# A change to a kernel

A Trainium2 kernel in raw Bass for eight cores. Each change is traced through the code before it is run; then its result is given, and at the end why.

## The inputs

From the reference program:

~~~python
D_MODEL = 1024
BATCH = 8
SEQ = 2048
DEPTH = 2
N_MIXERS = 2
HEAD_DIM = 64
HEADS_PER_GROUP = 5
DIL_WINDOWS = (128, 512, 2048)
DIL_RATES = (1, 4, 16)
N_GROUPS = len(DIL_RATES)
N_ATTN_HEADS = N_GROUPS * HEADS_PER_GROUP
ATTN_WIDTH = N_ATTN_HEADS * HEAD_DIM
BLOCK = 64
ROPE_THETA = 10000.0
CONV_WIDTH = 3
D_FF = 4 * D_MODEL
EPS = 1e-6
NEG_INF = -1e30
kernel_name = "hybrid_dilated_attn_shortconv_encoder"
def setup_inputs(seed: int = 0) -> dict:
    key = jax.random.key(seed)
    ks = jax.random.split(key, 20)
    f32 = jnp.float32
    def dense(k, fi, fo):
        return jax.random.normal(k, (fi, fo), f32) * fi ** -0.5
    def gain(k, n):
        return 1.0 + 0.02 * jax.random.normal(k, (n,), f32)
    return {
        "x": jax.random.normal(ks[0], (BATCH, SEQ, D_MODEL), f32),
        "l0_norm_mix": gain(ks[1], D_MODEL),
        "l0_w_qkv": dense(ks[2], D_MODEL, 3 * ATTN_WIDTH),
        "l0_q_norm": gain(ks[3], HEAD_DIM),
        "l0_k_norm": gain(ks[4], HEAD_DIM),
        "l0_w_o": dense(ks[5], ATTN_WIDTH, D_MODEL),
        "l0_norm_mlp": gain(ks[6], D_MODEL),
        "l0_w_up": dense(ks[7], D_MODEL, D_FF),
        "l0_w_down": dense(ks[8], D_FF, D_MODEL),
        "l1_norm_mix": gain(ks[9], D_MODEL),
        "l1_w_in": dense(ks[10], D_MODEL, 3 * D_MODEL),
        "l1_conv_w": jax.random.normal(ks[11], (CONV_WIDTH, D_MODEL), f32) * CONV_WIDTH ** -0.5,
        "l1_w_out": dense(ks[12], D_MODEL, D_MODEL),
        "l1_norm_mlp": gain(ks[13], D_MODEL),
        "l1_w_up": dense(ks[14], D_MODEL, D_FF),
        "l1_w_down": dense(ks[15], D_FF, D_MODEL),
        "final_norm": gain(ks[16], D_MODEL),
    }
~~~

## The kernel

This version passes the check below. Parts that the changes do not touch are left out, as marked.

~~~python
from contextlib import ExitStack
import numpy as np
import concourse.bass as bass
import concourse.mybir as mybir
from concourse.bass_utils import run_bass_kernel_spmd
F32 = mybir.dt.float32
BF16 = mybir.dt.bfloat16
AF = mybir.ActivationFunctionType
ALU = mybir.AluOpType
T = 2048
EPS = 1e-6
DILS = (1, 4, 16)
C_ON, C_O1, C_SEL, C_MB, C_M16, NCST = 0, 128, 256, 512, 1280, 1408
S_GN, S_GQ, S_CW, S_EPS, NSM = 0, 40, 44, 68, 70
U_HT, U_X, U_W, U_OT, U_V, U_DT, U_C = 0, 16384, 49152, 65536, 81920, 97280, 101376
U_SM = U_C + NCST
U_NB = U_SM + 192
U_RS = U_NB + 2048
U_END = 106416
A_E = U_W + 10752
A_B = (A_E + 12288, A_E + 16384, A_E + 20480, A_E + 36864)
H_E = A_E + 24576
CELL = 64
UNITS = [(0, 0), (1, 0), (2, 0), (2, 1), (1, 1), (0, 1)]
PMU = 5
FILL = 'v11 v10 p1 v20 v21 p2 p3 p4 p5 p6 p7'.split()
AHEAD = [0, 0, 0, 1, 1, 0, 0, 4]
PRI_P = [-1100, 300, 900, 3300, 4300, 4650, 6300, 6650]
PRI_R = [-150, 300, 1300, 2300, 3300, 4300, 6300, 6300]
PRI_V = [0, 800, 1310]
PRI_F = [5600, 7900]
PEB = [7]
PS_BASE = 1 << 20
class _Op:
    __slots__ = ("sbuf", "alts", "eng", "fn", "cost", "chan", "fill", "nbytes", "deps", "idx", "pri",
                 "pos", "sig", "sig_idx", "succ", "nwait", "ready", "start", "done", "waits")
class Prog:
    ENGS = ("pe", "act", "dve", "pool", "sp")
    def __init__(self):
        self.ops = []
        self.writer = {}
        self.readers = {}
        self.pri = 0.0
    @staticmethod
    def cells(rngs):
        for (half, lo, hi) in rngs:
            step = CELL if lo < PS_BASE else 1
            a, b = lo // step, (hi - 1) // step
            for h in ((0, 1) if half == 2 else (half,)):
                for c in range(a, b + 1):
                    yield (h, c) if lo < PS_BASE else (h + 4, c)
    def op(self, eng, fn, reads, writes, cost, chan=None, fill=None, nbytes=0):
        o = _Op()
        o.alts = eng if isinstance(eng, list) else [(eng, fn, cost)]
        o.eng, o.fn, o.cost = o.alts[0]
        o.chan, o.fill, o.nbytes = chan, fill, nbytes
        o.idx = len(self.ops)
        o.pri = self.pri
        o.sig = False
        deps = set()
        pe = o.eng == "pe"
        o.sbuf = all(r[1] < PS_BASE for r in reads)
        rc = list(self.cells(reads))
        wc = list(self.cells(writes))
        for c in rc:
            w = self.writer.get(c)
            if w is not None:
                deps.add(w)
            if c[0] >= 4 and not pe:
                deps.update(self.readers.get(c, ()))
        for c in wc:
            w = self.writer.get(c)
            if w is not None:
                deps.add(w)
            deps.update(self.readers.get(c, ()))
        for c in rc:
            self.readers.setdefault(c, set()).add(o)
        for c in wc:
            self.writer[c] = o
            self.readers[c] = set()
        deps.discard(o)
        if chan is not None:
            same = [d for d in deps if d.chan == chan and d.fill == fill]
            for d in same:
                deps.discard(d)
                deps |= d.deps
        o.deps = deps
        self.ops.append(o)
        return o
    LAT_PE, LAT_X, DMA_BW = 0.45, 0.2, 225e3
    def schedule(self):
        for o in self.ops:
            o.succ = []
            o.nwait = len(o.deps)
            o.ready = 0.0
        for o in self.ops:
            for d in o.deps:
                d.succ.append(o)
        avail = {e: set() for e in self.ENGS}
        def release(o):
            for a in o.alts:
                avail[a[0]].add(o)
        for o in self.ops:
            if o.nwait == 0:
                release(o)
        free = {e: 0.0 for e in self.ENGS}
        both = {"dve": 0.0, "pool": 0.0}
        hist, h0, full = [], 0, True
        qfree = {"sp": 0.0, "pool": 0.0, "act": 0.0}
        order = []
        n = len(self.ops)
        while len(order) < n:
            best = None
            for e in self.ENGS:
                m = min((o.ready for o in avail[e]), default=None)
                if m is None:
                    continue
                t = max(free[e], m)
                if best is None or t < best[0]:
                    best = (t, e)
            t, e = best
            pick = None
            for o in avail[e]:
                if o.ready <= t and (pick is None or (o.pri, o.idx) < (pick.pri, pick.idx)):
                    pick = o
            o = pick
            for a in o.alts:
                avail[a[0]].discard(o)
                if a[0] == e:
                    alt = a
            o.eng, o.fn, o.cost = alt
            if o.sbuf and e in both and o.chan is None:
                left = max(0.0, both["pool" if e == "dve" else "dve"] - t)
                o.cost += min(0.75 * left, 3 * o.cost) if e == "dve" else 0.25 * min(o.cost, left)
                both[e] = t + o.cost
            if e == "pe":
                while h0 < len(hist) and hist[h0][1] < t - 4:
                    h0 += 1
                load = sum(min(b, t) - max(a, t - 4) for a, b in hist[h0:]) / 4
                if full and load < 0.5 and t > 25:
                    full = False
                elif load > 0.93:
                    full = True
                if not full:
                    o.cost *= 2
                hist.append((t, t + o.cost))
            free[e] = t + o.cost
            if o.chan is not None:
                other = "pool" if e == "sp" else "sp"
                s = max(t + o.cost + 1.2, qfree[e])
                dur = o.nbytes / self.DMA_BW
                qfree[e] = s + dur + min(dur, max(0.0, qfree[other] - s))
                o.done = qfree[e] + 1.2
            else:
                o.done = t + o.cost
            o.start = t
            order.append(o)
            for s in o.succ:
                lat = 0.0
                if o.chan is None:
# ... lines 161 to 164 left out
                s.ready = max(s.ready, o.done + lat)
                s.nwait -= 1
                if s.nwait == 0:
                    release(s)
        self.order = order
        self.est = max(o.done for o in order)
    def emit(self, nc, stack):
# ... lines 172 to 183 left out
        for o in self.order:
            k = know[o.eng]
            need = {}
            for d in o.deps:
# ... lines 188 to 195 left out
                elif v == need[key][0]:
                    need[key][1].append(d)
            o.waits = []
            items = sorted(need.items(), key=lambda kv: -max(d.done for d in kv[1][1]))
            for key, (v, ds) in items:
                if k.get(key, -1) >= v:
                    continue
                k[key] = v
                o.waits.append((key, v, ds[0]))
                if key[0] == "e":
                    ds[0].sig = True
# ... lines 207 to 218 left out
        for e in self.ENGS:
            sems[("e", e)] = stack.enter_context(nc.semaphore("s_" + e))
        for c in count:
            sems[("c", c)] = stack.enter_context(nc.semaphore("c_" + c))
        block = stack.enter_context(nc.Block())
        chan_eng = {o.chan: o.eng for o in self.order if o.chan is not None}
        def run_stream(ename, eng):
            for o in streams[ename]:
                for key, v, d in o.waits:
                    eng.wait_ge(sems[key], 16 * v if key[0] == "c" else d.sig_idx)
                inst = o.fn(eng)
                if o.chan is not None:
                    inst.then_inc(sems[("c", o.chan)], 16)
                elif o.sig:
                    inst.then_inc(sems[("e", ename)], 1)
            for c, n in count.items():
                if chan_eng[c] == ename and know[ename].get(("c", c), 0) < n:
                    eng.wait_ge(sems[("c", c)], 16 * n)
# ... lines 237 to 241 left out
class _Ring:
    def __init__(self, ids):
        self.ids = list(ids)
        self.i = 0
    def next(self):
        b = self.ids[self.i % len(self.ids)]
        self.i += 1
        return b
class Buf:
    def __init__(self, arena, off, n, f32=False):
        assert off % 2 == 0 and off + n <= U_END, (off, n)
        self.off, self.n, self.f32 = off, n, f32
        self.ap = arena[:, off:off + n]
        if f32:
            self.ap = self.ap.bitcast(F32)
    def r(self, lo=0, hi=None, half=2):
        k = 2 if self.f32 else 1
        return (half, self.off + k * lo, self.off + (self.n if hi is None else k * hi))
def build_nc():
    nc = bass.Bass("TRN2", target_bir_lowering=False)
    def din(name, shape):
        return nc.dram_tensor(name, list(shape), F32, kind="ExternalInput").ap()
# ... lines 264 to 277 left out
    scr_d = nc.dram_tensor("scr", [2, 2, 4096], BF16, kind="Internal").ap()
    out_d = nc.dram_tensor("outT", [1024, T], F32, kind="ExternalOutput").ap()
    xv = xT_d.rearrange("(c p) t -> p c t", p=128)
    ov = out_d.rearrange("(c p) t -> p c t", p=128)
    with ExitStack() as st:
        arena = st.enter_context(nc.sbuf_tensor("arena", [128, U_END], BF16))
        psum = st.enter_context(nc.psum_tensor("psum", [128, 4096], F32))
        def B(off, n, f32=False):
            return Buf(arena, off, n, f32)
        def PS(b, lo=0, hi=512, rows=slice(0, 128)):
            return psum[rows, b * 512 + lo:b * 512 + hi]
        def PR(b, half=2, nb=1):
            return (half, PS_BASE + b, PS_BASE + b + nb)
        p = Prog()
        def c_act(n, src_psum=True):
            return 0.16 + 0.00083 * n if src_psum else 0.18 + 0.00089 * n
        def c_dve(n, fast):
            return 0.15 + 0.00053 * n if fast else 0.16 + 0.00104 * n
        def MMS(mms, R, W, scale=1.0):
            cost = 0.0
            for m in mms:
                nn = 1
                for s in m[2].shape[1:]:
                    nn *= s
                cost += max(nn, 100) / 2400.0 + 0.0015
            mms = list(mms)
            def fn(e):
                for (o, l, r, s0, s1) in mms:
                    i = e.matmul(o, lhsT=l, rhs=r, start=s0, stop=s1, skip_group_check=True)
                return i
            return p.op("pe", fn, R, W, cost * scale)
        def ACT(out, in_, func, R, W, n, scale=None, bias=None, ps=True):
            kw = {}
            if scale is not None:
                kw["scale"] = scale
            if bias is not None:
                kw["bias"] = bias
            return p.op("act", lambda e: e.activation(out=out, in_=in_, func=func, **kw), R, W,
                        c_act(n, ps) + (0.09 if scale is not None and not isinstance(scale, float) else 0))
        def TT(eng, out, in0, in1, op, R, W, n, fast=False):
            cost = c_dve(n, fast) if eng == "dve" else 0.35 + 0.002 * n
            return p.op(eng, lambda e: e.tensor_tensor(out=out, in0=in0, in1=in1, op=op), R, W, cost)
        def STT(out, in0, scalar, in1, op0, op1, R, W, n):
            return p.op("dve", lambda e: e.scalar_tensor_tensor(out=out, in0=in0, scalar=scalar, in1=in1,
                                                                op0=op0, op1=op1), R, W, c_dve(n, False) + 0.06)
        def CP(out, in_, R, W, n, engs=("act", "dve"), more=0.0):
            alts = []
            for e_ in engs:
                if e_ == "act":
                    alts.append(("act", lambda e: e.copy(out=out, in_=in_), c_act(n) + more))
                else:
                    alts.append((e_, lambda e: e.tensor_copy(out=out, in_=in_), c_dve(n, False) + more))
            return p.op(alts, None, R, W, None)
        def DMA(eng, out, in_, R, W, chan, fill, nbytes):
            return p.op(eng, lambda e: e.dma_start(out=out, in_=in_), R, W,
                        1.3 if eng == "sp" else 1.0, chan=chan, fill=fill, nbytes=nbytes)
        fills = {}
        def nfill(chan):
            fills[chan] = fills.get(chan, -1) + 1
            return fills[chan]
# ... lines 338 to 356 left out
        X = [[B(o + 1024 * i, 1024, True) for (o, k) in pt for i in range(k)] for pt in xparts]
        Wq = [B(U_W + 2048 * i, 2048) for i in range(3)]
        Wv = [B(U_W + 8704 + 2560 * i, 2560) for i in range(3)]
        Pb = [B(U_NB, 1024), B(U_NB + 1024, 1024), B(U_W + 6144, 1024), B(U_W + 7168, 1024)]
        oT = [B(U_OT + 2048 * u, 2048) for u in range(8)]
        Vb = [B(U_V + 5120 * g, 5120) for g in range(3)]
        dtots = [B(U_DT, 4096, True), B(U_HT + 12288, 4096, True)]
        cosf = B(U_DT, 4096, True)
        sinf = B(U_V + 10240, 4096, True)
        slots = [B(U_W + 4096 * i, 4096) for i in range(4)]
        onesN = cst.ap[:, C_ON:C_ON + 128]
        ones1 = cst.ap[:, C_O1:C_O1 + 128]
        CR1, CRS, CRM = cst.r(0, C_SEL), cst.r(C_SEL, C_MB), cst.r(C_MB, NCST)
        eps_ap = sm.ap[:, S_EPS:S_EPS + 1]
        def h_ap(kc, lo, n):
            return hT.ap[:, kc * 2048 + lo:kc * 2048 + lo + n]
        def h_r(kc, lo, n):
            return hT.r(kc * 2048 + lo, kc * 2048 + lo + n)
        def h_all(lo, n):
            return [h_r(kc, lo, n) for kc in range(8)]
        def xs(tt, c, lo, n):
            b = X[tt][c]
            return b.ap[:, lo:lo + n], b.r(lo, lo + n)
        def load_w(buf, dview, kc, cols_, chan, after=None):
            o = buf.ap[:, 0:kc * cols_].rearrange("p (c f) -> p c f", c=kc)
            d = DMA("pool", o, dview.rearrange("(c p) f -> p c f", p=128), [], [buf.r(0, kc * cols_)],
                    chan, nfill(chan), 128 * kc * cols_ * 4)
            if after is not None:
                d.deps.add(after)
            return o
# ... lines 387 to 409 left out
        def sq_at(gidx, c, c0, n):
            if gidx < 4:
                return h_ap(c, c0, n), h_r(c, c0, n)
            lo = n * c + 4096 * (c0 // 512 % 2)
            return hT.ap[:, lo:lo + n], hT.r(lo, lo + n)
        def norm_tile(gidx, src, c0, n, bank, out_fn, pool=False, on_pe=True, after=0):
            if not on_pe:
                square_sum(gidx, src, c0, n, bank)
            for c in range(8 if on_pe else 0):
                xa, xr = src(c)
                o, r_ = sq_at(gidx, c, c0, n)
                alts = [("act", lambda e, o=o, i=xa: e.activation(out=o, in_=i, func=AF.Square), c_act(n, False)),
                        ("dve", lambda e, o=o, i=xa: e.tensor_tensor(out=o, in0=i, in1=i, op=ALU.mult),
                         c_dve(n, False))]
                if pool:
                    alts.append(("pool", alts[1][1], 0.2 + 0.0019 * n))
                p.op(alts, None, [xr], [r_], None)
                MMS([(PS(bank, 0, n), onesN, o, c == 0, c == 7)], [CR1, r_], [PR(bank)])
            nb_ = (nrt[gidx] if gidx else nrs)[ni[0] % 2]
            ni[0] += 1
            rs = nb_.ap[:, 0:n]
            ACT(rs, PS(bank, 0, n), AF.Ln, [PR(bank), sm.r()], [nb_.r(0, n)], n, bias=eps_ap)
            ACT(rs, rs, AF.Exp, [nb_.r(0, n)], [nb_.r(0, n)], n, scale=-0.5, ps=False)
            p.pri += after
            for c in (0, 1, 4, 5, 2, 3, 6, 7):
                out_fn(gidx, c, c0, n, src(c), nb_)
            p.pri -= after
        def norm_to_hT(gidx, c, c0, n, src, nb_):
            STT(h_ap(c, c0, n), src[0], sm.ap[:, S_GN + gidx * 8 + c:S_GN + gidx * 8 + c + 1],
                nb_.ap[:, 0:n], ALU.mult, ALU.mult, [src[1], sm.r(), nb_.r(0, n)], [h_r(c, c0, n)], n)
        wq_ap = {}
        wv_ap = {}
        def load_wq(u):
            if u < 7:
                wq_ap[u] = load_w(Wq[u % 3], wqk_d[u], 8, 256, "wq%d" % (u % 3))
            else:
                wq_ap[u] = load_w(Wq[u % 3], wqk7_d, 8, 128, "wq%d" % (u % 3))
        def load_wv(g):
            wv_ap[g] = load_w(Wv[g], wv_d[g], 8, 320, "wv%d" % g)
        def load_x_chunk(tt):
            xb = Xin[tt]
            for hf in range(2):
                o = arena[:, xb[0].off + hf * 4096:xb[0].off + (hf + 1) * 4096].bitcast(F32)
                DMA("pool", o.rearrange("p (c t) -> p c t", c=4), xv[:, 4 * hf:4 * hf + 4, tt * 512:(tt + 1) * 512],
                    [], [xb[c].r() for c in range(4 * hf, 4 * hf + 4)], "xi%d" % (2 * tt + hf), 0, 1 << 20)
        p.pri = -1000
# ... lines 456 to 472 left out
        pp = _Ring([0, 1])
        def proj(u, whichs, tt, ring=None):
            W = wq_ap[u]
            rw = raws[u % 2]
            bs = [(w, (ring or pp).next()) for w in whichs]
            for ks in ([(kc,) for kc in range(8)] if len(bs) > 1 else [range(8)]):
                MMS([(PS(b), W[:, kc, 128 * w:128 * w + 128], h_ap(kc, tt * 512, 512), kc == 0, kc == 7)
                     for w, b in bs for kc in ks],
                    [Wq[u % 3].r()] + [h_r(kc, tt * 512, 512) for kc in ks], [PR(b) for w, b in bs])
            for w, b in bs:
                lo = 2048 * w + tt * 512
                CP(rw.ap[:, lo:lo + 512], PS(b), [PR(b)], [rw.r(lo, lo + 512)], 512)
# ... lines 485 to 526 left out
        rope_end = {}
        def rope_b(u, which, dst, rows=None):
            c0, c1 = 2048 * which, 2048 * which + 2048
            cs = slice(c0, c1)
# ... lines 531 to 542 left out
        def key_tile(g, kt):
            D = DILS[g]
            nb = 16 // D
            t0 = (kt // nb) + D * 128 * (kt % nb)
            return lambda a: a[:, t0:t0 + 127 * D + 1:D] if D > 1 else a[:, t0:t0 + 128]
        def vproj(g, kt, ring=None):
            W = wv_ap[g]
            sel = key_tile(g, kt)
            b = (ring or pp).next()
            rr = h_all(kt * 128, 128) if g == 0 else h_all(512 * (kt % 4), 512) if g == 1 else [hT.r()]
            MMS([(PS(b, 0, 320), sel(h_ap(kc, 0, 2048)), W[:, kc, :], kc == 0, kc == 7) for kc in range(8)],
                [Wv[g].r()] + rr, [PR(b)])
            CP(Vb[g].ap[:, kt * 320:(kt + 1) * 320], PS(b, 0, 320), [PR(b)],
               [Vb[g].r(kt * 320, (kt + 1) * 320)], 320)
        pP = _Ring(range(4))
        pS = _Ring([2, 4])
        pO = (6, 7)
        def mask_ap(off, dims):
            base = cst.ap[:, off:off + 1]
            return bass.AP(tensor=base.tensor, offset=base.offset, ap=[list(base.ap[0])] + dims)
        def attention(u, g, lanes, first, dtot, rings):
            D = DILS[g]
            nl = len(lanes)
            ncol = 128 if D == 16 else 256
            per = (512 if nl == 2 else 1024) // ncol
            def hs(h):
                return slice(64 * h, 64 * h + 64)
            nb = 16 // D
            wq = min(256, 128 * nb)
            def qsel(kt):
                r, b = kt // nb, kt % nb
                q0 = min(max(128 * b - 64, 0), 128 * nb - wq)
                t0 = r + D * q0
                return q0, (lambda a: a[:, t0:t0 + (wq - 1) * D + 1:D] if D > 1 else a[:, t0:t0 + wq])
            def contrib(kt, q0):
                if D == 16:
                    return [(kt // 4, (kt % 4) * 128, 0, 128)]
                if D == 4:
                    return [(kt // 4, q0, 0, 256)]
                out = []
                for B_ in range(q0 // 512, (q0 + 255) // 512 + 1):
                    lo, hi = max(q0, 512 * B_), min(q0 + 256, 512 * B_ + 512)
                    out.append((B_, lo - 512 * B_, lo - q0, hi - lo))
                return out
            need = {}
            for kt in range(16):
                for (B_, _, _, _) in contrib(kt, qsel(kt)[0]):
                    need[B_] = kt
            bo, bd = rings[0]
            cur = [0, True]
            late = []
            def out_mms(P, parts):
                nonlocal bo, bd
                B_, new = cur
                fin = need[B_] == parts[-1][1]
                mms = []
                for q, (i, kt, oc0, pc0, nn) in enumerate(parts):
                    st0, st1 = new and q == 0, fin and q == len(parts) - 1
                    for kind in range(2):
                        for l, (h, slot, qb, kb) in enumerate(lanes):
                            col = (l * 512 if nl == 2 else 0) + i * ncol
                            pa = P.ap[:, col + pc0:col + pc0 + nn]
                            if kind == 0:
                                mms.append((PS(bo, oc0, oc0 + nn, rows=hs(h)),
                                            Vb[g].ap[:, kt * 320 + slot * 64:kt * 320 + slot * 64 + 64],
                                            pa, st0, st1))
                            elif nl == 2:
                                mms.append((PS(bd, oc0, oc0 + nn, rows=hs(h)), ones1[:, 0:64], pa, st0, st1))
                            else:
                                mms.append((PS(bd, oc0, oc0 + nn), ones1, pa, st0, st1))
                wr = [PR(bo), PR(bd)] if nl == 2 else [PR(bo, lanes[0][0]), PR(bd)]
                MMS(mms, [P.r(), CR1] + [Vb[g].r(kt * 320, (kt + 1) * 320) for (_, kt, _, _, _) in parts], wr, 0.8)
                cur[1] = False
                if fin:
                    evacuate(B_)
                    cur[:] = [B_ + 1, True]
                    bo, bd = rings[(B_ + 1) % len(rings)]
            def evacuate(B_):
                rng = (0, 2048)
                bv = lambda a: a
                if D == 16:
                    tv = lambda a: a.rearrange("p (j s) -> p j s", s=16)[:, :, 4 * B_:4 * B_ + 4]
                    bv = lambda a: a.rearrange("p (s j) -> p j s", s=4)
                elif D == 4:
                    tv = lambda a: a[:, B_:B_ + 511 * 4 + 1:4]
                else:
                    tv = lambda a: a[:, 512 * B_:512 * B_ + 512]
                    rng = (512 * B_, 512 * B_ + 512)
                rows, half = (slice(0, 128), 2) if nl == 2 else (hs(lanes[0][0]), lanes[0][0])
                more = 0.0 if D == 1 else 0.7
                CP(tv(oT[u].ap[rows]), bv(PS(bo, rows=rows)), [PR(bo, half)], [oT[u].r(*rng, half=half)], 512, more=more)
                if first:
                    CP(tv(dtot.ap), bv(PS(bd)), [PR(bd)], [dtot.r(*rng)], 512, more=more / 2)
                else:
                    TT("dve", tv(dtot.ap), tv(dtot.ap), bv(PS(bd)), ALU.add,
                       [PR(bd), dtot.r(*rng)], [dtot.r(*rng)], 512)
            m0 = C_MB
            last = nb - 1
            on_pe = u >= PMU
            for s in range(16 // per):
                kts = list(range(s * per, (s + 1) * per))
                mms = []
                rd = []
                sb = pS.next()
                kinds = [0 if (k % (last + 1)) == 0 else (2 if (k % (last + 1)) == last else 1) for k in kts]
                for q in range(2 if on_pe else 0):
# ... lines 649 to 668 left out
                P = Pb[pP.next()]
# ... lines 670 to 695 left out
                by_block = {}
                for i, kt in enumerate(kts):
                    for (B_, oc0, pc0, nn) in contrib(kt, qsel(kt)[0]):
                        by_block.setdefault(B_, []).append((i, kt, oc0, pc0, nn))
                late += [(B_, P, by_block[B_]) for B_ in sorted(by_block)]
                while late:
                    now = [x for x in late if x[0] == cur[0]]
                    if not now:
                        break
                    late = [x for x in late if x[0] != cur[0]]
                    for (_, P_, parts) in now:
                        out_mms(P_, parts)
                yield
        def finalize(units, lo, n, dtot):
            a, r_ = dtot.ap[:, lo:lo + n], dtot.r(lo, lo + n)
            ACT(a, a, AF.Ln, [r_], [r_], n, ps=False)
            ACT(a, a, AF.Exp, [r_], [r_], n, scale=-1.0, ps=False)
            for u in units:
                rows, half = (slice(0, 64), 0) if u == 7 else (slice(0, 128), 2)
                o = oT[u].ap[rows, lo:lo + n]
                rr = oT[u].r(lo, lo + n, half)
                TT("dve", o, o, dtot.ap[rows, lo:lo + n], ALU.mult, [rr, dtot.r(lo, lo + n, half)], [rr], n)
        start_ring = _Ring(range(6))
        for tt in range(4):
# ... lines 720 to 724 left out
            p.pri = -100
            for kt in range(4 * tt, 4 * tt + 4):
                vproj(0, kt, start_ring)
        p.pri = -300
# ... lines 729 to 735 left out
        def unit_rope(u):
            rope_a(u)
            if u < 7:
                for w in range(2):
                    rope_b(u, w, [(qk[u % 2][w], 2)])
            else:
                a, b_ = qk[u % 2]
                rope_b(u, 0, [(a, 0), (b_, 0)], [(slice(0, 64), 0, 0), (slice(64, 128), 1, 1)])
        def unit_rope(u):
            rope_a(u)
            if u < 7:
                for w in range(2):
                    rope_b(u, w, [(qk[u % 2][w], 2)])
            else:
                a, b_ = qk[u % 2]
                rope_b(u, 0, [(a, 0), (b_, 0)], [(slice(0, 64), 0, 0), (slice(64, 128), 1, 1)])
        UG = [0, 1, 2, 0, 1, 2]
        USL = [(0, 1)] * 3 + [(2, 3)] * 3
        def proj_tiles(u):
            def one(w, tt):
                p.pri = PRI_P[u]
                if (w, tt) == (0, 0) and u + 2 < 8:
                    load_wq(u + 2)
                proj(u, (w,), tt)
            return [lambda w=w, tt=tt: one(w, tt) for w in range(2 if u < 7 else 1) for tt in range(4)]
        def v_tiles(g, pri):
            def one(kt):
                p.pri = pri
                vproj(g, kt)
            return [lambda kt=kt: one(kt) for kt in sorted(range(16), key=lambda k: k % (4 if g == 1 else 16))]
        def run(*steps):
            live = list(steps)
            while live:
                live = [g for g in live if next(g, g) is not g]
        def unit_att(u):
            p.pri = 1000 * u
            if u == PMU:
                DMA("pool", cst.ap[:, C_MB:NCST], bias_d[:, 0:NCST - C_MB], [], [CRM], "bias", 0,
                    128 * (NCST - C_MB) * 4)
                DMA("pool", ident.ap, bias_d[:, NCST - C_MB:], [], [ident.r()], "ident", 0, 1 << 16)
            q_, k_ = qk[u % 2]
            if u < 6:
                g, pr = UNITS[u]
                run(attention(u, g, [(0, 2 * pr, q_, k_), (1, 2 * pr + 1, q_, k_)], u % 3 == 0, dtots[0], [pO]))
                if u % 3 == 2:
                    p.pri = PRI_F[u // 3]
                    for tt in range(4):
                        finalize([u - 2, u - 1, u], tt * 512, 512, dtots[0])
            elif u == 6:
                p.op("pool", lambda e, a=dtots[1].ap: e.memset(a, 0.0), [], [dtots[1].r()], 2.5)
                run(attention(6, 1, [(0, 4, q_, k_)], False, dtots[1], [pO]),
                    attention(6, 2, [(1, 4, q_, k_)], False, dtots[1], [(0, 1)]))
            else:
                run(attention(7, 0, [(0, 4, q_, k_)], False, dtots[1], [pO, (0, 1)]))
        wo_t = [B(U_W + 9728 + 1024 * i, 1024) for i in range(6)] + [B(U_V + 11264, 1024), B(U_V + 10240, 1024)]
        def load_wo(us):
            for i in us:
                DMA("pool", wo_t[i].ap, wo_d[i], [], [wo_t[i].r()], "wo%d" % i, 0, 128 * 4096)
        nxr = [0]
        def load_x(tt):
            c = 0
            for (off, k) in xparts[tt]:
                while k:
                    m = min(k, 4)
                    o = arena[:, off:off + 1024 * m].bitcast(F32).rearrange("p (c t) -> p c t", c=m)
                    DMA("pool", o, xv[:, c:c + m, tt * 512:(tt + 1) * 512],
                        [], [X[tt][i].r() for i in range(c, c + m)], "xr%d" % nxr[0], 0, m << 18)
                    nxr[0], c, off, k = nxr[0] + 1, c + m, off + 1024 * m, k - m
        def add_x(tt, c, lo, n, b):
            xa, xr = xs(tt, c, lo, n)
            TT("dve", xa, xa, PS(b, 0, n), ALU.add, [xr, PR(b)], [xr], n)
        def wo_mm(b, oc, tt, us, part):
            cs, cols = slice(oc * 128, (oc + 1) * 128), slice(tt * 512, (tt + 1) * 512)
            K = [64 if u == 7 else 128 for u in us]
            MMS([(PS(b), wo_t[u].ap[0:k, cs], oT[u].ap[0:k, cols], u == us[0] and part != 1,
                  u == us[-1] and part != 0) for u, k in zip(us, K)],
                [wo_t[u].r(half=0 if u == 7 else 2) for u in us] +
                [oT[u].r(tt * 512, tt * 512 + 512, 0 if u == 7 else 2) for u in us], [PR(b)])
        fill, mark = [], {0: AHEAD[0]}
# ... lines 815 to 838 left out
                    load_x(2)
                    load_wo((6, 7))
            fill[i]()
        unit_att(7)
        p.pri = 7500
        load_x(3)
        main = _Ring(range(8))
        def norm_x(gidx, tt, lo, n, fn):
            norm_tile(gidx, lambda c: xs(tt, c, lo, n), tt * 512 + lo, n, main.next(), fn, on_pe=gidx in (1, 3) or tt > 1 or (gidx == 4 and tt), after=11)
        hE = [[B(H_E + 6144 * q + 2048 * i, 2048) for i in range(3)] for q in range(2)]
        aB = [B(o, 4096) for o in A_B]
        aE = [[B(A_E + 6144 * q + 1536 * m, 1536) for q in range(2)] for m in range(4)]
        We = [B(U_W + 1536 * i, 1536) for i in range(2)]
# ... lines 852 to 854 left out
        ri, wn, en, pn = [0], [0], [0], [0]
        def ew(out, a, b, op, n, engs=("dve",)):
            alts = [(e_, lambda e: e.tensor_tensor(out=out[0], in0=a[0], in1=b[0], op=op),
                     c_dve(n, True) if e_ == "dve" else 0.25 + 0.002 * n) for e_ in engs]
            p.op(alts, None, a[1] + b[1], out[1], None)
        def two(x, y):
            (ax, rx), (ay, ry) = x, y
            return bass.AP(tensor=ax.tensor, offset=ax.offset,
                           ap=[list(ax.ap[0]), [ay.offset - ax.offset, 2]] + [list(d) for d in ax.ap[1:]]), rx + ry
        def h_sums(q):
            def blk(j, tt, k):
                v = hT.ap[:, j * 8192:(j + 1) * 8192].rearrange("p (k t) -> p k t", k=4)
                return v[:, k:k + 2, tt * 512:tt * 512 + 512], [h_r(4 * j + k + i, tt * 512, 512) for i in range(2)]
            for k in (0, 2):
                b11, b12, b21, b22 = [blk(j, 2 * q + n, k) for j in range(2) for n in range(2)]
                t2, t4, t3 = [(b.ap.rearrange("p (k t) -> p k t", k=4)[:, k:k + 2, :], [b.r(512 * k, 512 * k + 1024)])
                              for b in hE[q]]
                ew(t3, b12, b22, ALU.subtract, 1024)
                ew(b12, b11, b12, ALU.subtract, 1024)
                ew(t2, b22, b12, ALU.add, 1024)
                ew(t4, b21, t2, ALU.subtract, 1024)
        def a_sums(m, q):
            b11, b12, b21, b22 = [(a, [r]) for j in range(2) for a, r in [a_blk(m, j, 2 * q + n) for n in range(2)]]
            t2, t4, t3 = [(aE[m][q].ap[:, 512 * i:512 * i + 512], [aE[m][q].r(512 * i, 512 * i + 512)])
                          for i in range(3)]
            ew(two(t3, b12), two(b12, b11), two(b22, b12), ALU.subtract, 1024)
            ew(t2, b22, b12, ALU.add, 512)
            ew(t4, b21, t2, ALU.subtract, 512)
        A11, A12, S1, A22, S2, S3, S4, A21 = range(8)
        class Weights:
            def __init__(w, dview, pri, buf=None, ext=None, after=None):
                keep, p.pri = p.pri, pri
                if buf is None:
                    i = wn[0] % 3
                    wn[0] += 1
                    buf, chan = Ws[i], "w%d" % i
                else:
                    buf, chan = buf
                if ext is None:
                    ext = We[en[0] % 2]
                    en[0] += 1
                lo = [(buf, 0), (buf, 512), (buf, 1024), (buf, 1536), (ext, 0), (ext, 512), (ext, 1024), (buf, 1024)]
                if ext.n == 2048:
                    lo[2] = (ext, 1536)
                w.at = [(b.ap[:, x:x + 512], [b.r(x, x + 512)]) for b, x in lo]
                d = DMA("pool", buf.ap, dview, [], [buf.r()], chan, nfill(chan), 1 << 20)
                if after is not None:
                    d.deps.add(after)
                engs = ("dve",)
                b = w.at
                if ext.n == 2048 or ext.off < buf.off or ext.off > buf.off:
                    ew(two(b[S3], b[S1]), two(b[A11], b[A21]), two(b[A21], b[A22]), ALU.add, 1024, engs)
                else:
                    ew(b[S3], b[A11], b[A21], ALU.add, 512, engs)
                    ew(b[S1], b[A21], b[A22], ALU.add, 512, engs)
                ew(b[S2], b[A11], b[S1], ALU.add, 512, engs)
                ew(b[S4], b[A12], b[S2], ALU.add, 512, engs)
                p.pri = keep
            def lhs(w, x, kp):
                return w.at[x][0][:, 128 * kp:128 * kp + 128]
# ... lines 915 to 918 left out
            def prod(bank, x, name, fresh):
                aps, rr = zip(*[Bop(name, kp) for kp in range(4)])
                MMS([(PS(bank), W.lhs(x, kp), aps[kp], fresh and kp == 0, kp == 3) for kp in range(4)],
                    W.at[x][1] + list(rr), [PR(bank)])
# ... lines 923 to 949 left out
        def h_op(q):
            def get(name, kp):
                if name in ("T2", "T3", "T4"):
                    b = hE[q][{"T2": 0, "T4": 1, "T3": 2}[name]]
                    return b.ap[:, 512 * kp:512 * kp + 512], b.r(512 * kp, 512 * kp + 512)
                kc, tt = {"11": (kp, 2 * q), "21": (4 + kp, 2 * q), "T1": (kp, 2 * q + 1),
                          "22": (4 + kp, 2 * q + 1)}[name]
                return h_ap(kc, tt * 512, 512), h_r(kc, tt * 512, 512)
            return get
        def a_blk(m, j, tt):
            lo = 2048 * j + 512 * tt
            return aB[m].ap[:, lo:lo + 512], aB[m].r(lo, lo + 512)
        def a_op(q):
            def get(name, kp):
                if name in ("T2", "T3", "T4"):
                    i = {"T2": 0, "T4": 1, "T3": 2}[name]
                    return aE[kp][q].ap[:, 512 * i:512 * i + 512], aE[kp][q].r(512 * i, 512 * i + 512)
                j, n = {"11": (0, 0), "21": (1, 0), "T1": (0, 1), "22": (1, 1)}[name]
                return a_blk(kp, j, 2 * q + n)
            return get
        def up_evac(m, q, pri, comb):
            done = []
            def evac(i, n, b, more=None):
                r = rb_[ri[0] % 4]
                ri[0] += 1
# ... lines 975 to 989 left out
        def down_evac(mp, q):
            def evac(i, n, b, more=None):
                add_x(2 * q + n, 2 * mp + i, 0, 512, b)
                if more is not None:
                    xa, xr = xs(2 * q + n, 2 * mp + i, 0, 512)
                    TT("dve", xa, xa, more.ap, ALU.subtract, [xr, more.r()], [xr], 512)
            return evac
        def mlp(l, base, plain, tail):
            z = aE[0][1].off
            wn[0] = 0
            for pr in range(4):
                b0 = base + 1000 * pr
                steps = {}
                for m in range(4):
# ... lines 1004 to 1008 left out
                    W = Weights(wup_d[l][4 * pr + m], pri - 120, buf, ext, rope_end[7] if l == pr == 0 and m < 2 else None)
# ... lines 1010 to 1018 left out
                if pr < 3:
                    for m in range(4):
                        pri = b0 + 50 * m
                        W = Weights(wdn_d[l][pr, m], pri - 120)
# ... lines 1023 to 1033 left out
                for k, (tt, lo, n) in enumerate(plain):
                    p.pri = pri + 10 + 10 * k
                    for oc in range(8):
                        b, i = main.next(), oc % 2
                        W = W4[oc // 2]
                        mms, rr = [], [r for x in (A11, A12, A21, A22) for r in W.at[x][1]]
                        for kp in range(4):
                            for j in range(2):
# ... lines 1042 to 1044 left out
                                rr.append(ar)
                        MMS(mms, rr, [PR(b)])
                        add_x(tt, oc, lo, n, b)
                    p.pri += 5
                    tail(tt, lo, n)
        def a_raw(m, j, tt, lo, n):
            lo += 2048 * j + 512 * tt
            return aB[m].ap[:, lo:lo + n], aB[m].r(lo, lo + n)
        for tt in range(4):
            p.pri = 8000 + 10 * tt
            finalize([6, 7], tt * 512, 512, dtots[1])
        for tt in range(4):
            p.pri = 8000 + 10 * tt
            for oc in range(8):
                b = main.next()
                wo_mm(b, oc, tt, range(6), 0)
                wo_mm(b, oc, tt, (6, 7), 1)
                add_x(tt, oc, 0, 512, b)
            p.pri = 8000 + 10 * tt + 5
            norm_x(1, tt, 0, 512, norm_to_hT)
            if tt % 2:
                p.pri = 8000 + 10 * tt + 17
                h_sums(tt // 2)
# ... lines 1068 to 1071 left out
        def next_slot(dview, kc, cols_):
            i = wk["n"] % 3
            wk["n"] += 1
            return load_w(slots[i], dview, kc, cols_, "s%d" % i), slots[i]
# ... lines 1076 to 1080 left out
        p.pri = 20000
# ... lines 1082 to 1119 left out
        for tt in range(4):
            p.pri = 21000 + 10 * tt
            for oc in range(8):
                b = main.next()
                def mm(kc):
                    return (PS(b), wout_t[kc].ap[:, oc * 128:(oc + 1) * 128],
                            zT.ap[:, kc * 2048 + tt * 512:kc * 2048 + tt * 512 + 512], kc == 0, kc == 7)
                def zr(kc):
                    return zT.r(kc * 2048 + tt * 512, kc * 2048 + tt * 512 + 512)
# ... lines 1129 to 1156 left out
HROWS = np.arange(64) // 2 + 32 * (np.arange(64) % 2)
def _consts():
    half = 32
    inv = (np.float32(10000.0) ** (-np.arange(half, dtype=np.float32) / np.float32(half))).astype(np.float32)
    pos = np.arange(T, dtype=np.float32)
# ... lines 1162 to 1179 left out
    bd = np.kron(np.eye(2), np.full((64, 64), 1.0 / 64)).astype(np.float32)
    bias = np.concatenate([-30000.0 * (1.0 - cst[:, C_MB:NCST]), np.eye(128)], axis=1).astype(np.float32)
    return cst, rope, bd, bias
def _up_blocks(w):
    return np.ascontiguousarray(w.reshape(2, 4, 128, 16, 2, 128).transpose(3, 2, 4, 0, 1, 5)).reshape(16, 128, 2048)
def _down_blocks(w):
    return np.ascontiguousarray(
        w.reshape(4, 4, 2, 128, 4, 2, 128).transpose(0, 4, 3, 5, 2, 1, 6)).reshape(4, 4, 128, 2048)
def _prep_shared(inp):
# ... lines 1189 to 1191 left out
    units = [(g, (2 * pr, 2 * pr + 1)) for g, pr in UNITS]
# ... lines 1193 to 1210 left out
    for i, gv in enumerate([gq, gk, gq[partner], gk[partner]]):
        sm[:, S_GQ + i] = np.tile(gv[HROWS], 2)
# ... lines 1213 to 1221 left out
    cst, rope, bd, bias = _consts()
# ... lines 1223 to 1227 left out
    }
def run(inputs, n_cores=8):
    x = np.asarray(inputs["x"], dtype=np.float32)
    shared = _prep_shared(inputs)
    nc = build_nc()
    in_maps = []
    for b in range(n_cores):
        m = dict(shared)
        m["xT"] = np.ascontiguousarray(x[b].T)
        in_maps.append(m)
    res = run_bass_kernel_spmd(nc, in_maps, core_ids=list(range(n_cores)))
    out = np.stack([np.ascontiguousarray(r["outT"].T) for r in res.results], axis=0)
    return out.astype(np.float32)
def kernel(**inputs):
    return run(inputs, n_cores=8)
~~~

## The check

Each version is built for the chip and then run in the instruction-level simulator with its race detector on. The run must end, and the outputs must be finite and agree with the reference within bounds. A version can fail by a data race, a semaphore race, a deadlock, NaN or inf, wrong values, a read of memory that it has not written, or a refusal by the build. The simulator fills memory that was never written with NaN and refuses most reads of bytes that still belong to an earlier tile. The race detector takes semaphore waits and drains, with what follows from them, as order. Queue order serves between TensorE's matmuls and transposes, except in the row-tile case below; on another engine it does not order a compute instruction's write after an earlier compute instruction's read, whatever the distance. It also counts as data races, when nothing orders them, two engines on one PSUM bank and 32-partition quadrant, reads included; two matmuls from different row tiles of one tiling mode into one bank and quadrant; and two Pool instructions in which different Q7 cores both read or both write the same 16 partitions, the cores being counted from each operand's start partition. A wait on an engine's compute instruction covers its earlier compute instructions. Most reads of SBUF or PSUM bytes last written under another tensor's name are refused, padding included.

## Change 1, to the kernel above

~~~diff
--- before.py
+++ after.py
@@ -28,12 +28,14 @@
 PRI_P = [-1100, 300, 900, 3300, 4300, 4650, 6300, 6650]
 PRI_R = [-150, 300, 1300, 2300, 3300, 4300, 6300, 6300]
 PRI_V = [0, 800, 1310]
-PRI_F = [5600, 7900]
+PRI_F = [5600, 6900]
+EARLY = (0, 1)
+BACK = (0, 1)
 PEB = [7]
 PS_BASE = 1 << 20
 class _Op:
     __slots__ = ("sbuf", "alts", "eng", "fn", "cost", "chan", "fill", "nbytes", "deps", "idx", "pri",
-                 "pos", "sig", "sig_idx", "succ", "nwait", "ready", "start", "done", "waits")
+                 "cells", "pos", "sig", "sig_idx", "succ", "nwait", "ready", "start", "done", "waits")
 class Prog:
     ENGS = ("pe", "act", "dve", "pool", "sp")
     def __init__(self):
@@ -57,6 +59,7 @@
         o.idx = len(self.ops)
         o.pri = self.pri
         o.sig = False
+        o.cells = 0.0
         deps = set()
         pe = o.eng == "pe"
         o.sbuf = all(r[1] < PS_BASE for r in reads)
@@ -105,7 +108,7 @@
                 release(o)
         free = {e: 0.0 for e in self.ENGS}
         both = {"dve": 0.0, "pool": 0.0}
-        hist, h0, full = [], 0, True
+        span, mark, work, full = 8192 / 2400.0, 30.0, 0.0, True
         qfree = {"sp": 0.0, "pool": 0.0, "act": 0.0}
         order = []
         n = len(self.ops)
@@ -134,16 +137,11 @@
                 o.cost += min(0.75 * left, 3 * o.cost) if e == "dve" else 0.25 * min(o.cost, left)
                 both[e] = t + o.cost
             if e == "pe":
-                while h0 < len(hist) and hist[h0][1] < t - 4:
-                    h0 += 1
-                load = sum(min(b, t) - max(a, t - 4) for a, b in hist[h0:]) / 4
-                if full and load < 0.5 and t > 25:
-                    full = False
-                elif load > 0.93:
-                    full = True
+                while t >= mark:
+                    full, work, mark = work >= 1.3, 0.0, mark + span
                 if not full:
                     o.cost *= 2
-                hist.append((t, t + o.cost))
+                work += o.cells
             free[e] = t + o.cost
             if o.chan is not None:
                 other = "pool" if e == "sp" else "sp"
@@ -294,18 +292,23 @@
         def c_dve(n, fast):
             return 0.15 + 0.00053 * n if fast else 0.16 + 0.00104 * n
         def MMS(mms, R, W, scale=1.0):
-            cost = 0.0
+            cost = cells = 0.0
             for m in mms:
-                nn = 1
+                nn, mm = 1, 1
                 for s in m[2].shape[1:]:
                     nn *= s
+                for s in m[1].shape[1:]:
+                    mm *= s
                 cost += max(nn, 100) / 2400.0 + 0.0015
+                cells += nn / 2400.0 * m[1].shape[0] * mm / 16384.0
             mms = list(mms)
             def fn(e):
                 for (o, l, r, s0, s1) in mms:
                     i = e.matmul(o, lhsT=l, rhs=r, start=s0, stop=s1, skip_group_check=True)
                 return i
-            return p.op("pe", fn, R, W, cost * scale)
+            o = p.op("pe", fn, R, W, cost * scale)
+            o.cells = cells
+            return o
         def ACT(out, in_, func, R, W, n, scale=None, bias=None, ps=True):
             kw = {}
             if scale is not None:
@@ -360,6 +363,7 @@
         Pb = [B(U_NB, 1024), B(U_NB + 1024, 1024), B(U_W + 6144, 1024), B(U_W + 7168, 1024)]
         oT = [B(U_OT + 2048 * u, 2048) for u in range(8)]
         Vb = [B(U_V + 5120 * g, 5120) for g in range(3)]
+        V1 = [B(U_HT + 2048 * g, 2048) for g in range(3)]
         dtots = [B(U_DT, 4096, True), B(U_HT + 12288, 4096, True)]
         cosf = B(U_DT, 4096, True)
         sinf = B(U_V + 10240, 4096, True)
@@ -598,20 +602,22 @@
                 mms = []
                 for q, (i, kt, oc0, pc0, nn) in enumerate(parts):
                     st0, st1 = new and q == 0, fin and q == len(parts) - 1
-                    for kind in range(2):
+                    for kind in range(nl):
                         for l, (h, slot, qb, kb) in enumerate(lanes):
                             col = (l * 512 if nl == 2 else 0) + i * ncol
                             pa = P.ap[:, col + pc0:col + pc0 + nn]
+                            if nl == 1:
+                                mms.append((PS(bo, oc0, oc0 + nn), V1[g].ap[:, kt * 128:kt * 128 + 128], pa, st0, st1))
+                                continue
                             if kind == 0:
                                 mms.append((PS(bo, oc0, oc0 + nn, rows=hs(h)),
                                             Vb[g].ap[:, kt * 320 + slot * 64:kt * 320 + slot * 64 + 64],
                                             pa, st0, st1))
-                            elif nl == 2:
+                            else:
                                 mms.append((PS(bd, oc0, oc0 + nn, rows=hs(h)), ones1[:, 0:64], pa, st0, st1))
-                            else:
-                                mms.append((PS(bd, oc0, oc0 + nn), ones1, pa, st0, st1))
-                wr = [PR(bo), PR(bd)] if nl == 2 else [PR(bo, lanes[0][0]), PR(bd)]
-                MMS(mms, [P.r(), CR1] + [Vb[g].r(kt * 320, (kt + 1) * 320) for (_, kt, _, _, _) in parts], wr, 0.8)
+                wr = [PR(bo), PR(bd)] if nl == 2 else [PR(bo)]
+                MMS(mms, [P.r(), CR1] + [Vb[g].r(kt * 320, (kt + 1) * 320) if nl == 2 else V1[g].r(kt * 128, kt * 128 + 128)
+                                      for (_, kt, _, _, _) in parts], wr, 0.8 if nl == 2 else 1.0)
                 cur[1] = False
                 if fin:
                     evacuate(B_)
@@ -630,6 +636,11 @@
                     rng = (512 * B_, 512 * B_ + 512)
                 rows, half = (slice(0, 128), 2) if nl == 2 else (hs(lanes[0][0]), lanes[0][0])
                 more = 0.0 if D == 1 else 0.7
+                if nl == 1:
+                    CP(tv(oT[u].ap[rows]), bv(PS(bo, rows=hs(0))), [PR(bo, 0)], [oT[u].r(*rng, half=half)], 512, more=more)
+                    TT("dve", tv(dtot.ap[hs(1)]), tv(dtot.ap[hs(1)]), bv(PS(bo, rows=hs(1))), ALU.add,
+                       [PR(bo, 1), dtot.r(*rng, half=1)], [dtot.r(*rng, half=1)], 512)
+                    return
                 CP(tv(oT[u].ap[rows]), bv(PS(bo, rows=rows)), [PR(bo, half)], [oT[u].r(*rng, half=half)], 512, more=more)
                 if first:
                     CP(tv(dtot.ap), bv(PS(bd)), [PR(bd)], [dtot.r(*rng)], 512, more=more / 2)
@@ -708,8 +719,14 @@
                 yield
         def finalize(units, lo, n, dtot):
             a, r_ = dtot.ap[:, lo:lo + n], dtot.r(lo, lo + n)
-            ACT(a, a, AF.Ln, [r_], [r_], n, ps=False)
-            ACT(a, a, AF.Exp, [r_], [r_], n, scale=-1.0, ps=False)
+            if 7 in units:
+                b, rb = dtot.ap[64:128, lo:lo + n], dtot.r(lo, lo + n, 1)
+                ACT(b, b, AF.Ln, [rb], [rb], n, ps=False)
+                ACT(dtot.ap[0:64, lo:lo + n], b, AF.Exp, [rb], [dtot.r(lo, lo + n, 0)], n, scale=-1.0, ps=False)
+                ACT(b, b, AF.Exp, [rb], [rb], n, scale=-1.0, ps=False)
+            else:
+                ACT(a, a, AF.Ln, [r_], [r_], n, ps=False)
+                ACT(a, a, AF.Exp, [r_], [r_], n, scale=-1.0, ps=False)
             for u in units:
                 rows, half = (slice(0, 64), 0) if u == 7 else (slice(0, 128), 2)
                 o = oT[u].ap[rows, lo:lo + n]
@@ -782,11 +799,18 @@
                     for tt in range(4):
                         finalize([u - 2, u - 1, u], tt * 512, 512, dtots[0])
             elif u == 6:
-                p.op("pool", lambda e, a=dtots[1].ap: e.memset(a, 0.0), [], [dtots[1].r()], 2.5)
-                run(attention(6, 1, [(0, 4, q_, k_)], False, dtots[1], [pO]),
-                    attention(6, 2, [(1, 4, q_, k_)], False, dtots[1], [(0, 1)]))
+                p.pri = 5950
+                for g in (1, 2, 0):
+                    v = V1[g].ap.rearrange("p (k d) -> p k d", k=16)
+                    p.op("pool", lambda e, a=v[:, :, 64:128]: e.memset(a, 1.0), [], [V1[g].r()], 1.0)
+                    s_ = Vb[g].ap.rearrange("p (k d) -> p k d", k=16)[:, :, 256:320]
+                    p.op("dve", lambda e, a=v[:, :, 0:64], b=s_: e.tensor_copy(out=a, in_=b), [Vb[g].r()], [V1[g].r()], 0.7)
+                p.pri = 6000
+                p.op("pool", lambda e, a=dtots[1].ap[64:128]: e.memset(a, 0.0), [], [dtots[1].r(half=1)], 2.5)
+                run(attention(6, 1, [(0, 4, q_, k_)], False, dtots[1], [(6, 6)]),
+                    attention(6, 2, [(1, 4, q_, k_)], False, dtots[1], [(7, 7)]))
             else:
-                run(attention(7, 0, [(0, 4, q_, k_)], False, dtots[1], [pO, (0, 1)]))
+                run(attention(7, 0, [(0, 4, q_, k_)], False, dtots[1], [(6, 6), (7, 7)]))
         wo_t = [B(U_W + 9728 + 1024 * i, 1024) for i in range(6)] + [B(U_V + 11264, 1024), B(U_V + 10240, 1024)]
         def load_wo(us):
             for i in us:
@@ -842,6 +866,12 @@
         unit_att(7)
         p.pri = 7500
         load_x(3)
+        for tt in EARLY:
+            p.pri = 7600 + 10 * tt
+            for oc in range(8):
+                b = pp.next()
+                wo_mm(b, oc, tt, range(6), 2)
+                add_x(tt, oc, 0, 512, b)
         main = _Ring(range(8))
         def norm_x(gidx, tt, lo, n, fn):
             norm_tile(gidx, lambda c: xs(tt, c, lo, n), tt * 512 + lo, n, main.next(), fn, on_pe=gidx in (1, 3) or tt > 1 or (gidx == 4 and tt), after=11)
@@ -1057,8 +1087,15 @@
             p.pri = 8000 + 10 * tt
             for oc in range(8):
                 b = main.next()
-                wo_mm(b, oc, tt, range(6), 0)
-                wo_mm(b, oc, tt, (6, 7), 1)
+                if tt in EARLY and oc % 2 in BACK:
+                    xa, xr = xs(tt, oc, 0, 512)
+                    ACT(PS(b), xa, AF.Copy, [xr], [PR(b)], 512, scale=1.0, ps=False)
+                    wo_mm(b, oc, tt, (6, 7), 1)
+                    ACT(xa, PS(b), AF.Copy, [PR(b)], [xr], 512, scale=1.0)
+                    continue
+                if tt not in EARLY:
+                    wo_mm(b, oc, tt, range(6), 0)
+                wo_mm(b, oc, tt, (6, 7), 2 if tt in EARLY else 1)
                 add_x(tt, oc, 0, 512, b)
             p.pri = 8000 + 10 * tt + 5
             norm_x(1, tt, 0, 512, norm_to_hT)
~~~

### Trace

1. The hunks in order.
- Constants: `PRI_F[1]` becomes 6900; new `EARLY = (0, 1)`, `BACK = (0, 1)`.
- `cells` slot, the PE clock model in `schedule`, and `MMS`: cost estimates only.
- `V1[g] = B(U_HT + 2048*g, 2048)`: arena elements 0..6143, inside hT.
- `out_mms`, nl == 1: one matmul with lhsT `V1[g]` [128,128] into bank `bo`, all 128 partitions.
- `evacuate`, nl == 1: copy of `bo` rows 0:64 into `oT[u]`; add of rows 64:128 into `dtot[64:128]`.
- `finalize` for units [6, 7]: Ln on rows 64:128, Exp into rows 0:64, then into rows 64:128.
- `unit_att(6)`: builds V1, memsets `dtots[1][64:128]`; rings (6,6), (7,7); unit 7 alternates banks 6 and 7.
- EARLY loop: tt 0 and 1, units 0..5 on `pp` banks 0/1, added into X.
- Final w_o loop: for tt 0 and 1, ScalarE copies X into bank `b`, `wo_mm(..., 1)`, ScalarE copies back.

2. Cost model. `Prog.op` derives `deps` from cells in trace order, and priority and cost only choose among ready ops. The new model alters the order of issue, not the edges. `o.cells` is an instance slot on `_Op` and `cells` a static method on `Prog`, so the names do not clash. `while t >= mark` advances `mark` by 3.41 each trip and ends.

3. V1 over hT. It covers chunks kc 0..2 of hT (elements 0..6143); `dtots[1]` starts at 12288, so the two are disjoint. Is hT still read after `unit_att(6)` is traced? The fill loop is left out (lines 815 to 838). The existing `dtots[1]` memset at the same point overwrites hT chunks 6 and 7, which every `proj` and `vproj` reads through `h_ap(kc, ...)` for kc 0..7. Those reads therefore come earlier in the trace, and `deps.update(self.readers.get(c, ()))` orders the V1 writes after them. Later `norm_to_hT` writes get the same edge from V1's readers.

4. V1 contents. The memset covers columns 64:128 of each of 16 key tiles; the copy fills 0:64 from `Vb[g]` columns 256:320, which is slot 4 × 64. Both declare `V1[g].r()`, so the DVE copy waits on the Pool memset. 16 × 128 = 2048 elements are all written. Both operands are bf16 SBUF, legal for Pool and DVE, and every access is under the name `arena`. `wo_t[6]`, `wo_t[7]` overlay `Vb[2]` (U_V+10240 on); their DMA declares `wo_t[i].r()` and so follows whichever readers of `Vb[2]` were traced earlier. Where `load_wo((6, 7))` falls against `unit_att(6)` is left out. The Pool neighbours (three memsets, DMA issue) each start at partition 0, and the `dtots[1]` memset starts at 64 on different bytes.

5. Single-lane matmul. Output rows 0:64 hold P·V, rows 64:128 hold the sum of P, with `st0` on the first part of a block. One group is open per bank: g=1 on bank 6, g=2 on bank 7. After `evacuate(B_)` the next block's `wr = [PR(bo)]` depends on both readers, halves 0 and 1. Unit 7 runs banks 6, 7, 6, 7 for B_ = 0..3 by `rings[(B_ + 1) % 2]`.

6. Evacuation. The copy reads quadrants 0–1 and the DVE add reads quadrants 2–3 of the same bank; different quadrants are no conflict. For lane h=1 the copy goes from PSUM partitions 0:64 to SBUF 64:128, each a dim-0 range with its own start. The add has one SBUF input and one PSUM input, both starting at 64. Two attentions add into the same `dtot` cells and are chained by `writer`.

7. `finalize([6, 7])`. Rows 64:128 were zeroed, then summed over three groups. Ln is in place; the first Exp writes rows 0:64 of the same columns, so those rows are written before the `TT` reads them; the in-place Exp depends on that reader of `rb`. How `emit` turns a same-engine edge into a wait is partly left out. The values are 1/denominator on both halves, as needed.

8. EARLY loop. `part = 2` gives start `u == us[0] and part != 1` true for u=0 and stop true for u=5: a complete group of K=128 matmuls over all of bank 0 or 1. `oT[3..5]` were finalized earlier in the trace, and X[0], X[1] are loaded by left-out lines. These matmuls leave written-bits set on banks 0 and 1 only.

9. Seeded accumulation. `oc % 2 in BACK` is true for every oc, so for tt=0 `main.next()` yields banks 0..7 for oc 0..7. `norm_x` takes one more; tt=1 then runs banks 1..7, 0. With `part = 1` the start flag is false on both matmuls. The Trainium skill, "PSUM — Partial Sum Buffer", states that ScalarE writes leave the bits alone, and that a matmul without `first_mm` adds where the bit is set and overwrites where an earlier `first_mm` left it clear. The result is right only if the last matmuls on each bank set every column on every quadrant. The Copy operands are legal: fp32 PSUM output, a float scale, ACT and PE ordered by `PR(b)`.

10. Bits bank by bank, at tt=0.
- Banks 0, 1: the EARLY groups wrote 512 columns × 128 partitions, all set.
- Banks 6, 7: unit 7 blocks 2 and 3, D=1, M=128. For block 3 (queries 1536..2047), q0 = min(128·b − 64, 1792): kt 11 has q0 1344 and covers up to 1600, kt 12 1472..1728, kt 13 1600..1856, kt 14 1728..1984, kt 15 1792..2048. All columns are written after the single start, so the bits are set. Block 2 is covered alike by kt 7..12.
- Banks 2..5: the score banks of `pS = _Ring([2, 4])`. The last users are unit 7's scores: nl=1, ncol=256, per=4, four steps, 1024 columns over `sb`, `sb+1`. With `on_pe` true, the loop `for q in range(2 ...)` comes first, and its body and the score matmuls are left out (lines 649 to 695). If each 256-column score matmul carries its own start, the second in a bank clears the first's bits, and columns 0:256 would overwrite the seed and lose x. If the bias matmul opens the bank and the scores accumulate onto it, all bits end set. The printed lines show a bias and `ident` load for this mode but not the flags.

11. At tt=1 each bank's last matmuls are either the seeded pair (K=128, then K=64, M=128, 512 columns, no clear) or the `norm_tile` group with `onesN` [128,128] over 512 columns; both leave every bit set. The K=128 then K=64 pair into one bank uses two tiling modes, outside the rule on row tiles of one mode. The value is x + early part + units 6, 7, copied back in fp32.

12. Weighing. No printed line yields a race, an unwritten read or an illegal operand. The riskiest new access is `wo_mm(b, oc, tt, (6, 7), 1)` on a ScalarE seed; it is closed for banks 0, 1 by the EARLY `wo_mm(b, oc, tt, range(6), 2)`, and for 6, 7 by the M=128 `V1[g]` matmul, while banks 2..5 depend on unprinted flags, with wrong values as the possible failure. The cross-partition copies come second, as a possible refusal. The forecast is a pass, with moderate confidence.

Verdict before the run: it passes the check (chance of passing: 62 in 100).

### Result

The version failed with a data race.

~~~text
RaceCondition: Serialization hazard (Pool instruction with Q7 core 4 writing SBUF partitions 64-79 then Pool instruction with Q7 core 0 writing SBUF partitions 64-79): the earlier instruction is Pool instruction #47 and engine Pool is only synchronized with Pool instructions through #32 when the current instruction issues; two Q7 cores both reading, or both writing, the same 16 SBUF partitions at the same time can corrupt data and hang the Pool engine (seen on trn2 hardware). Make the Pool engine wait for the earlier instruction's completion before it issues the current one.
Earlier instruction:
I-13475 :  PL Memset out=[dt.bfloat16@arena_set+64:[[106416, 128], [128, 16], [1, 64]]] mode=Const constant=16256  update:S[s_pool]++1
Current instruction:
I-13476 :  PL Memset out=[dt.float32@arena_set+3411456:[[53208, 64], [1, 2048]]] mode=Const constant=0  update:S[s_pool]++1
~~~

## Trying a fix

Both instructions are new memsets in `unit_att(6)`. The earlier one, `[106416, 128], [128, 16], [1, 64]` at +64 with 16256 (bf16 1.0), fills `V1[0]`, last of `for g in (1, 2, 0)`. The current one starts at 3411456 = 64 × 53208 + 6144, which is `dtots[1].ap[64:128]`. Cores count from the operand's start partition, so core 4 of the first and core 0 of the second both write partitions 64-79. Step 4 saw the start at 64 but dismissed it because the bytes differ; the hazard goes by partitions. The two share no cell, so `deps` gives no wait. The slice `[64:128]` set this off. A repair needs equal core numbering or a Pool wait. Clearing all 128 partitions, as before the change, gives the first without an artificial edge.

~~~diff
--- before.py
+++ after.py
@@ -807,5 +807,5 @@
                     p.op("dve", lambda e, a=v[:, :, 0:64], b=s_: e.tensor_copy(out=a, in_=b), [Vb[g].r()], [V1[g].r()], 0.7)
                 p.pri = 6000
-                p.op("pool", lambda e, a=dtots[1].ap[64:128]: e.memset(a, 0.0), [], [dtots[1].r(half=1)], 2.5)
+                p.op("pool", lambda e, a=dtots[1].ap: e.memset(a, 0.0), [], [dtots[1].r()], 2.5)
                 run(attention(6, 1, [(0, 4, q_, k_)], False, dtots[1], [(6, 6)]),
                     attention(6, 2, [(1, 4, q_, k_)], False, dtots[1], [(7, 7)]))
~~~

All four memsets now start at partition 0, so core k serves the same 16 partitions in each. The declared range covers both halves, so the Exp into rows 0:64 follows the memset, and no space is added. The remaining risk is hidden faults: written-bits of banks 2 to 5 under the ScalarE seed rest on unprinted score flags, and the new issue order may expose another unsynchronised pair. The bias load makes a bank-wide opening matmul likely, so a pass is favoured. Chance of passing: 77 in 100.

The patched version passed the check.

The run confirms that clearing from partition 0 cures the fault; the patched version was not run on a chip. It gives up only the half-height clear. "Both instructions are new memsets" is wrong for the second: the kernel already had it and the change narrowed it. "A repair needs equal core numbering or a Pool wait" is too narrow: a DVE memset would also do. The forecast's bank-opening matmul was a guess at left-out lines.

## Why change 1 failed

The rule comes from the check's description and the message: Q7 cores are counted from each operand's start partition, and different cores may not both write the same 16 partitions without a wait. Before the change the memset of `dtots[1].ap` started at partition 0, where its cores match those of any full-height Pool instruction. The message says such pairs can corrupt data and hang Pool, as seen on trn2; on a chip this was not run.

The trace in hindsight. Step 4 reached the pair and dismissed it: "The Pool neighbours (three memsets, DMA issue) each start at partition 0, and the `dtots[1]` memset starts at 64 on different bytes." It assumed that disjoint bytes make two Pool instructions safe, but bytes play no part in the check's rule. The hazard could be seen from printed lines; whether some other wait on Pool fell between the two rested on the schedule. Step 12's "No printed line yields a race" is therefore false. Step 3's argument about hT readers rested on the earlier memset's place, not on printed fill lines. The access that step 12 called riskiest, the ScalarE-seeded `wo_mm(b, oc, tt, (6, 7), 1)`, stands unchanged in the patched version, so its values were within the bounds, which is shown for the simulator only.

To carry over. When a change adds a Pool compute instruction, or moves the partition at which one of its operands starts, map Q7 cores to 16-partition groups from each operand's start for it and for the other Pool compute instructions near it. If different cores both write, or both read, the same group, look for a wait or drain that makes Pool wait for the earlier one before it issues the later, even when the bytes are disjoint.
